# A change to a kernel

A Trainium2 kernel in raw Bass. Each change is traced through the code before it is run; then its result is given, and at the end why.

## The inputs

From the reference program:

~~~python
D_MODEL = 1024
BATCH = 1
SEQ = 256
DEPTH = 2
N_META = 16
NORM_EPS = 1e-6
RWKV_HEADS = 8
RWKV_HEAD_DIM = 64
RWKV_WIDTH = RWKV_HEADS * RWKV_HEAD_DIM
LORA_W = 64
LORA_A = 64
LORA_G = 128
RWKV_IN = 3 * RWKV_WIDTH + LORA_W + LORA_A + LORA_G
GN_EPS = 64e-5
LRU_BLOCKS = 8
LRU_BLOCK = 64
LRU_WIDTH = LRU_BLOCKS * LRU_BLOCK
CONV_WIDTH = 4
LRU_C = 8.0
EVEN_IN = RWKV_IN + 2 * LRU_WIDTH
EVEN_MIX = RWKV_WIDTH + LRU_WIDTH
GLA_HEADS = 4
GLA_DK = 128
GLA_DV = 256
GLA_KEY_WIDTH = GLA_HEADS * GLA_DK
GLA_VAL_WIDTH = GLA_HEADS * GLA_DV
GLA_LORA = 16
GLA_TAU = 16.0
GLA_CHUNK = 64
ODD_IN = 2 * GLA_KEY_WIDTH + 2 * GLA_VAL_WIDTH + GLA_LORA
N_GROUPS = 4
EXPERTS_PER_GROUP = 8
N_EXPERTS = N_GROUPS * EXPERTS_PER_GROUP
TOP_K = 2
EXPERT_FF = 256
N_EVEN = (DEPTH + 1) // 2
N_ODD = DEPTH // 2
kernel_name = 'hybrid_rwkv7_rglru_gla_hmoe'
~~~

The reference program's inputs, by name, type and shape:

~~~text
x: float32 [1, 256, 1024]
meta: float32 [16, 1024]
e_norm: float32 [1, 1024]
e_w_in: float32 [1, 1024, 2816]
e_mu: float32 [1, 1792]
e_decay0: float32 [1, 512]
e_decay_up: float32 [1, 64, 512]
e_iclr0: float32 [1, 512]
e_iclr_up: float32 [1, 64, 512]
e_gate_up: float32 [1, 128, 512]
e_k_k: float32 [1, 512]
e_k_a: float32 [1, 512]
e_r_k: float32 [1, 512]
e_ln_g: float32 [1, 512]
e_ln_b: float32 [1, 512]
e_conv_w: float32 [1, 4, 512]
e_conv_b: float32 [1, 512]
e_lru_wa: float32 [1, 8, 64, 64]
e_lru_ba: float32 [1, 512]
e_lru_wx: float32 [1, 8, 64, 64]
e_lru_bx: float32 [1, 512]
e_lru_lambda: float32 [1, 512]
e_w_out: float32 [1, 1024, 1024]
o_norm: float32 [1, 1024]
o_w_in: float32 [1, 1024, 3088]
o_g_up: float32 [1, 16, 512]
o_g_b: float32 [1, 512]
o_head_gain: float32 [1, 1024]
o_w_out: float32 [1, 1024, 1024]
m_norm: float32 [2, 1024]
m_w_group: float32 [2, 1024, 4]
m_b_group: float32 [2, 4]
m_w_router: float32 [2, 1024, 32]
m_b_router: float32 [2, 32]
m_w_gate: float32 [2, 32, 1024, 256]
m_w_up: float32 [2, 32, 1024, 256]
m_w_down: float32 [2, 32, 256, 1024]
final_norm: float32 [1024]
~~~

## The kernel

This version passes the check below. Parts that the changes do not touch are left out, as marked.

~~~python
from contextlib import ExitStack
import concourse.bass as bass
from concourse import mybir
ALU = mybir.AluOpType
ACT = mybir.ActivationFunctionType
AXX = mybir.AxisListType.X
F32 = mybir.dt.float32
BF16 = mybir.dt.bfloat16
I32 = mybir.dt.int32
U32 = mybir.dt.uint32
P = 128
D = 1024
KD = D // P
META = 16
SEQ = 256
T = META + SEQ
L = 64
NC = 5
TP = NC * L
PAD = TP - T
# ... lines 21 to 23 left out
O_IN = 3088
NE = 32
# ... lines 26 to 31 stand in the diff
TILES = [(META, P), (META + P, P), (0, META)]
PV = {}
# ... lines 34 to 38 left out
    _at += _rows
NPV = _at
# ... lines 41 to 47 stand in the diff
            return ctx.enter_context(nc.sbuf_tensor(name, shape, dt))
        def sem(name):
            return ctx.enter_context(nc.semaphore(name))
        ps = ctx.enter_context(nc.psum_tensor("ps", [P, 8, 512], F32))
        RA = sb("RA", [P, 12288])
        W = sb("W", [P, 21 * SLAB])
        U = sb("U", [P, 8192])
        hT = sb("hT", [P, KD, T])
        ident = sb("ident", [P, P])
# ... lines 57 to 59 left out
        before = sb("before", [P, P])
# ... lines 61 to 67 left out
        slam = sb("slam", [P, 8, 4])
        omka = sb("omka", [P, 4])
        epsb = sb("epsb", [P, 2])
# ... lines 71 to 78 stand in the diff
                n *= d
            v = W[:, first * SLAB:first * SLAB + n]
# ... lines 81 to 84 left out
        S = {}
        def s(name):
            if name not in S:
                S[name] = sem(name)
            return S[name]
# ... lines 90 to 98 left out
        X, XT, YY = (arr(i, NC, 4, L) for i in (3, 4, 5))
# ... lines 100 to 123 left out
        PT = arr(14, 3, 4, L)
# ... lines 125 to 129 left out
        sqG = arr(10, 8, T)
        elast = sb("elast", [P, 4, NC])
# ... lines 132 to 154 stand in the diff
        rsM = rt(T)
        LG = rt(3, NG + NE)
        BI = rt(NG + NE)
        gmax, gsum, v1, v2, w1, w2 = (rt(3) for _ in range(6))
        eg, ohg, sg4 = rt(3, NG), rt(3, NG), rt(3, NG)
# ... lines 160 to 177 stand in the diff
        @block.sync
        def _(sp):
            sp_passes = {-1: 0}
            for n, (t0, cnt) in enumerate(TILES):
                src = a["x"][0, t0 - META:t0 - META + cnt, :] if t0 else a["meta"]
                sp.dma_start(xtok[0:cnt, n, :], src).then_inc(s("ld_x"), 16)
            w_in = a["e_w_in"][0].rearrange("(p k) c -> p k c", k=KD)
            for g in range(11):
                if g >= 6:
                    sp.wait_ge(s("proj_done"), 2 * (g - 5))
                c0 = E_TILES[2 * g] * P
                sp.dma_start(wring[:, g % 6], w_in[:, :, c0:c0 + 2 * P]).then_inc(s(f"ld_w{g % 6}"), 16)
            sp.wait_ge(s("h_ready"), 5)
            sp.dma_start(wout, a["e_w_out"][0].rearrange("(k p) d -> p k d", p=P)).then_inc(s("ld_wout"), 16)
            def experts(y):
# ... lines 193 to 215 stand in the diff
            sp.wait_ge(s("pe_end"), 1)
            w_o = a["o_w_in"][0].rearrange("(p k) c -> p k c", k=KD)
            for g, (c0, w) in enumerate(O_GROUPS):
                if g >= 6:
                    sp.wait_ge(s("o_grp"), g - 5)
# ... lines 221 to 227 stand in the diff
            for n in range(2):
                sp.wait_ge(s("out_set"), n + 1)
                sp.dma_start(out[0, n * P:(n + 1) * P, :], yrow[:, n, 0, :]).then_inc(s("st_out"), 16)
            sp.wait_ge(s("st_out"), 32)
        @block.scalar
        def _(act):
            act_passes = {-1: 0}
            n_link = [0]
            def link(ins):
                n_link[0] += 1
                ins.then_inc(s("act_chain"), 1)
                act.wait_ge(s("act_chain"), n_link[0])
# ... lines 240 to 265 left out
            def evac(n):
                m = E_TILES[n]
                act.wait_ge(s("proj_done"), n + 1)
                src = ps[:, n % 4, 0:T]
                if 14 <= m < 18:
                    dst = xb[:, m - 14, 3:T + 3]
                elif m >= 18:
                    dst = gb[:, m - 18]
                else:
# ... lines 275 to 279 left out
                    dst = raw[:, i % 4, 1:T + 1]
# ... lines 281 to 339 left out
            for n in range(5 * NC):
                act.wait_ge(s("y_done"), n + 1)
                nc.scalar.activation(YY[:, n % NC], ps[:, 4 + n % 2, 0:256].rearrange("p (j v) -> p j v", j=4),
                                     ACT.Copy).then_inc(s("y_evac"), 1)
            for c in range(NC):
# ... lines 345 to 351 left out
                nc.scalar.activation(oT[:, :, c * L:(c + 1) * L], ps[:, 2, 0:256].rearrange("p (j v) -> p j v", j=4),
                                     ACT.Copy).then_inc(s("o_evac"), 1)
# ... lines 354 to 366 left out
            def experts(y):
                p0 = act_passes[y - 1]
# ... lines 369 to 371 left out
                act.dma_start(BI[:, 0:NG], a["m_b_group"][y:y + 1, :].broadcast_to([P, NG])).then_inc(s("ld_bi"), 16)
# ... lines 373 to 413 stand in the diff
            act.dma_start(gupO[:, :], a["o_g_up"][0]).then_inc(s("ld_gupO"), 16)
            norm(2, xnO, rsO, ("h_ready", 10))
            for n in range(29):
                act.wait_ge(s("oproj"), n + 1)
                b = ps[:, n % 4]
                if n == 0:
                    args = (gdT, b[0:16, 0:T], ACT.Copy)
                elif n < 5:
                    args = (qO[:, n - 1, PAD:TP], b[:, 0:T], ACT.Copy)
                elif n < 9:
                    args = (kO[:, n - 5, PAD:TP], b[:, 0:T], ACT.Copy)
                elif n < 21:
                    g, t = (n - 9) // 3, (n - 9) % 3
                    rows = 64 if t == 2 else P
                    args = (Vo[0:rows, t, g * 256:(g + 1) * 256], b[0:rows, 0:256], ACT.Copy)
                else:
                    args = (rr[:, n - 21], b[:, 0:T], ACT.Silu)
# ... lines 431 to 476 left out
        def _(pool):
            pool_passes = {-1: 0}
            n_link = [0]
            def link(ins):
                n_link[0] += 1
                ins.then_inc(s("pool_chain"), 1)
                pool.wait_ge(s("pool_chain"), n_link[0])
            def keep(dst, src, pattern, base, mult=1, op=ALU.is_ge):
                link(pool.affine_select(out=dst, in_=src, pattern=pattern, compare_op=op, fill=0.0, base=base,
                                        channel_multiplier=mult))
# ... lines 487 to 489 left out
            pool.sem_inc(s("consts"), 1)
# ... lines 491 to 500 left out
            for h in range(2):
                r = slice(64 * h, 64 * h + 64)
                for lev in range(6):
                    m = 1 << lev
                    nb = L // (2 * m)
                    dst = m_lev[r, lev, :].rearrange("p (b x r) -> p b x r", x=2, r=m)[:, :, 1, :]
                    one = ones[r, 0:nb * m].rearrange("p (b r) -> p b r", r=m)
                    keep(dst, one, [[-2 * m, nb], [0, m]], 0)
# ... lines 509 to 546 stand in the diff
        @block.tensor
        def _(pe):
# ... lines 549 to 559 left out
            pe.transpose(ps[:, 5, 0:NPV], pvr[0:NPV, :], ident[0:NPV, 0:NPV]).then_inc(s("pv_tr"), 1)
# ... lines 561 to 687 left out
            def out_proj(y):
                pe.wait_ge(s("ld_wout"), 16 * (y + 1))
                pe.wait_ge(s("mix_ready"), y + 1)
                for m in range(KD):
                    if m >= 4:
                        pe.wait_ge(s("res_add"), KD * y + m - 3)
# ... lines 694 to 701 left out
            def experts(y):
                p0 = pe_passes[y - 1]
# ... lines 704 to 722 left out
                for n, t in enumerate(terms):
                    for i, (lhs, rhs) in enumerate(t):
                        ins = pe.matmul(ps[:, 7, n * NE:(n + 1) * NE], lhs, rhs, start=(i == 0), stop=(i == len(t) - 1))
# ... lines 726 to 784 stand in the diff
                        pe.wait_ge(s("y_sum"), n + 1)
# ... lines 786 to 791 left out
                else:
                    pe.wait_ge(s("y_sum"), 4)
                    for n, (t0, cnt) in enumerate(TILES[:2]):
                        for k in range(KD):
# ... lines 796 to 801 stand in the diff
                return
# ... lines 803 to 806 left out
            for g, (c0, w) in enumerate(O_GROUPS):
# ... lines 808 to 817 left out
                for j, (rows, n, lhs, rhs) in enumerate(todo):
# ... lines 819 to 824 left out
                    if j == len(todo) - 1:
                        pe.wait_ge(s("oproj"), unit)
                        pe.sem_inc(s("o_grp"), 1)
# ... lines 828 to 883 left out
        def _(v):
            v_passes = {-1: 0}
            n_link = [0]
            def link(ins):
                n_link[0] += 1
                ins.then_inc(s("dve_chain"), 1)
                v.wait_ge(s("dve_chain"), n_link[0])
# ... lines 891 to 1039 left out
            for n in range(5 * NC):
# ... lines 1041 to 1047 left out
                tt(XT[:, c], XT[:, c], z[:, 1], ALU.subtract).then_inc(s("z_used"), 1)
                if lev < 5:
                    v.wait_ge(s("z_used"), n + 1)
                    v.sem_inc(s("x_set"), 1)
            v.wait_ge(s("pm_done"), NC)
            v.memset(ST, 0.0).then_inc(s("st_set"), 1)
            for c in range(NC):
# ... lines 1055 to 1058 left out
                tt(ST, STn, dlast[:, :, c:c + 1].to_broadcast([P, 4, L]), ALU.mult).then_inc(s("st_set"), 1)
# ... lines 1060 to 1066 left out
            for j in range(4):
                v.wait_ge(s("aux_evac"), 34 + j)
                link(v.reciprocal(root[:, j, 0:T], root[:, j, 0:T]))
                link(tt(oT[:, j, PAD:TP], oT[:, j, PAD:TP], root[:, j, 0:T], ALU.mult))
                link(v.tensor_scalar(oT[:, j, PAD:TP], oT[:, j, PAD:TP], col("ln_g", j), col("ln_b", j), ALU.mult, ALU.add))
# ... lines 1072 to 1083 stand in the diff
                for k in range(KD):
                    stt(out=dst[:, k], in0=hT[:, k], scalar=gains[:, gain, k:k + 1], in1=scratch,
                        op0=ALU.mult, op1=ALU.mult).then_inc(s("xn"), 1)
            def wide3(x, n):
# ... lines 1088 to 1101 stand in the diff
                for n, (_, cnt) in enumerate(TILES):
                    ins = tt(LG[0:cnt, n], ps[0:cnt, 6, n * 36:n * 36 + 36], BI[0:cnt], ALU.add)
                link(ins)
                link(v.tensor_reduce(gmax, LG[:, :, 0:NG], AXX, ALU.max))
                tt(eg, LG[:, :, 0:NG], wide3(gmax, NG), ALU.subtract).then_inc(s("route_in"), 1)
# ... lines 1107 to 1114 left out
                tt(w2, v2, v1, ALU.subtract).then_inc(s("route_in"), 1)
# ... lines 1116 to 1123 left out
                for o, oh in ((O1, oh1), (O2, oh2)):
                    for g in range(NG):
                        ins = tt(o[:, :, 8 * g:8 * g + 8], oh, ohg[:, :, g:g + 1].to_broadcast([P, 3, 8]), ALU.mult)
                link(ins)
                tt(AA, O1, O2, ALU.add).then_inc(s("A_set"), 1)
# ... lines 1129 to 1195 stand in the diff
                        continue
                    v.wait_ge(s(f"ld_y{n}"), 32 * (y + 1))
# ... lines 1198 to 1201 left out
            for i in range(5):
                v.wait_ge(s("h_tr"), i + 6)
                if i < 4:
                    t0 = TILES[i // 2][0]
                    k0 = 4 * (i % 2)
                    dst, src = hT[:, k0:k0 + 4, t0:t0 + P], ps[:, i, :].rearrange("p (k t) -> p k t", k=4)
                else:
                    dst, src = hT[:, :, 0:META], ps[:, 4, 0:P].rearrange("p (k t) -> p k t", k=8)
                tt(dst, dst, src, ALU.add).then_inc(s("h_ready"), 1)
# ... lines 1211 to 1220 left out
            v.sem_inc(s("opads"), 1)
# ... lines 1222 to 1226 left out
            v.tensor_tensor_scan(flat(CU), reset[:, :], flat(LA), 0.0, ALU.mult, ALU.add).then_inc(s("cu_set"), 1)
# ... lines 1228 to 1247 left out
            def pt_add(i):
                v.wait_ge(s("pt_done"), i + 1)
                mask = id64[:, :] if i == 0 else m_lev[:, 6 - i]
                for rows, sl, bk, n in ((slice(0, P), slice(0, 2), 2 * (i % 2), 8), (slice(0, 64), slice(2, 3), 2 * (i % 2) + 1, 4)):
                    dst = (PT if i == 0 else PTt)[rows, sl].rearrange("p s h t -> p (s h) t")
# ... lines 1253 to 1313 left out
def kernel(**inputs):
# ... lines 1315 to 1318 left out
    arrays, args = {}, {}
    for name in _INS:
        x = _np.ascontiguousarray(inputs[name])
# ... lines 1322 to 1329 stand in the diff
~~~

## The check

Each version is built for the chip and then run in the instruction-level simulator with its race detector on. The run must end, and the outputs must be finite and agree with the reference within bounds. A version can fail by a data race, a semaphore race, a deadlock, NaN or inf, wrong values, a read of memory that it has not written, or a refusal by the build. The simulator fills memory that was never written with NaN and refuses most reads of bytes that still belong to an earlier tile. The race detector takes semaphore waits and drains, with what follows from them, as order. Queue order serves between TensorE's matmuls and transposes, except in the row-tile case below; on another engine it does not order a compute instruction's write after an earlier compute instruction's read, whatever the distance. It also counts as data races, when nothing orders them, two engines on one PSUM bank and 32-partition quadrant, reads included; two matmuls from different row tiles of one tiling mode into one bank and quadrant; and two Pool instructions in which different Q7 cores both read or both write the same 16 partitions, the cores being counted from each operand's start partition. A wait on an engine's compute instruction covers its earlier compute instructions. Most reads of SBUF or PSUM bytes last written under another tensor's name are refused, padding included.

## Change 1, to the kernel above

~~~diff
--- before.py
+++ after.py
@@ -26,6 +26,7 @@
 NG = 4
 FF = 256
 NPAIR = NE // 2
+NIT = NPAIR // 2
 SLOTS = 64
 SLAB = 4 * TP
 FAR = 4096.0
@@ -41,7 +42,7 @@
 O_GROUPS = [(2048, 16), (0, 256), (256, 256), (512, 256), (768, 256)] + [(1024 + 256 * i, 256) for i in range(4)] \
     + [(2064 + 256 * i, 256) for i in range(4)]
 E_TILES = [14, 15, 16, 17, 18, 19, 20, 21, 12, 13, 4, 5, 6, 7, 0, 1, 2, 3, 8, 9, 10, 11]
-def program(nc, a, out, xn_dram, y_dram, upto=9):
+def program(nc, a, out, y_dram, upto=9):
     ctx = ExitStack()
     with ctx:
         def sb(name, shape, dt=F32):
@@ -71,8 +72,12 @@
         dlast = sb("dlast", [P, 4, NC])
         wr = sb("wr", [P, KD, NG + NE])
         np_i = sb("np_i", [P, 2], I32)
-        iota_i = sb("iota_i", [P, SLOTS], I32)
+        iota_b = sb("iota_b", [P, SLOTS], BF16)
+        rev = sb("rev", [P, 8])
+        lims = sb("lims", [P, 5])
         tok_i = sb("tok_i", [P, 3], I32)
+        tok_l = sb("tok_l", [P, 3], I32)
+        tokp = sb("tokp", [P, 2, 3])
         def arr(first, *dims):
             n = 1
             for d in dims:
@@ -132,23 +137,31 @@
         gupO = sb("gupO", [16, 4 * P])
         PLACE = {1: (0, 0), 2: (0, 1), 3: (1, 0), 4: (1, 1), 0: (2, 0)}
         slot_w = [RA[:, 0:12288].rearrange("p (e w) -> p e w", e=2), W[:, 0:12288].rearrange("p (e w) -> p e w", e=2)]
-        xrow = U[:, 0:3 * D].rearrange("p (t d) -> p t d", t=3)
-        yst = U[:, 0:2 * D].rearrange("p (s d) -> p s d", s=2)
-        xg = U[:, 3072:5120].rearrange("p (s d) -> p s d", s=2)
-        xgT = U[:, 5120:7168].rearrange("p (s k t) -> p s k t", s=2, k=KD)
-        sil, hid = U[:, 7168:7424], U[:, 7424:7680]
-        hidT = U[:, 7680:7936].rearrange("p (k t) -> p k t", k=2)
-        R = W[:, 12288:18432].rearrange("p (t e c) -> p t e c", t=3, e=NE)
+        xpart = U[:, 0:3072].bitcast(BF16).rearrange("p (t x d) -> p t x d", t=2, x=3)
+        xmeta = U[0:96, 3072:3584].bitcast(BF16)
+        xgT = U[:, 3584:5632].rearrange("p (k t) -> p k t", k=KD)
+        sil, hid = U[:, 5632:5888], U[:, 5888:6144]
+        hidT = U[:, 6144:6400].rearrange("p (k t) -> p k t", k=2)
+        Rb = U[:, 6400:6656].bitcast(BF16).rearrange("p (t c) -> p t c", t=2)
+        Rm = U[0:96, 6656:6784].bitcast(BF16)
+        tbs = U[:, 6784:6806].rearrange("p (b x) -> p b x", b=2)
+        sel = U[:, 6806:6814].rearrange("p (b x) -> p b x", b=2)
+        ix = U[:, 6816:6818]
+        inext, icur = (U[:, i:i + 2].bitcast(U32) for i in (6820, 6822))
+        wnext, wcur = U[:, 6824:6826], U[:, 6826:6828]
+        yst = W[:, 12288:14336].rearrange("p (s d) -> p s d", s=2)
+        rest = W[:, 14336:17408].rearrange("p (u d) -> p u d", u=6)
         yrow = W[:, 12288:18432].rearrange("p (t x d) -> p t x d", t=3, x=2)
         at = [18432]
         def rt(*dims, dt=F32):
             n = 1
             for d in dims:
                 n *= d
-            v = W[:, at[0]:at[0] + n]
-            at[0] += n
+            w = n if dt != BF16 else (n + 1) // 2
+            v = W[:, at[0]:at[0] + w]
+            at[0] += w
             if dt != F32:
-                v = v.bitcast(dt)
+                v = v.bitcast(dt)[:, 0:n]
             names = " ".join("abcd"[:len(dims)])
             return v.rearrange(f"p ({names}) -> p {names}", **{"abcd"[i]: d for i, d in enumerate(dims)}) \
                 if len(dims) > 1 else v
@@ -160,18 +173,9 @@
         pe4 = rt(3, NG, 8)
         el, oh1, oh2, s8 = (rt(3, 8) for _ in range(4))
         O1, O2, AA, WT, RM = (rt(3, NE) for _ in range(5))
-        cnt = rt(NE)
-        io = rt(SLOTS)
-        tokf = rt(3)
-        lims, cmp5 = rt(5), rt(5)
-        cmx = rt(1)
-        VV = rt(3, NPAIR, 6)
-        TB = rt(NPAIR, 6)
-        K2, WS, GI, SI = (rt(NPAIR) for _ in range(4))
-        GU, SU = rt(NPAIR, dt=U32), rt(NPAIR, dt=U32)
-        gc = [rt(1, dt=U32) for _ in range(2)]
-        sc = [rt(1, dt=U32) for _ in range(2)]
-        wc = [rt(1) for _ in range(2)]
+        RMx = rt(NE)
+        cmp5, cmx = rt(5), rt(1)
+        VV = rt(3, NPAIR, 12, dt=BF16)
         fnb = arr(0, D)
         fss = rt(2)
         assert at[0] <= 19 * SLAB
@@ -193,23 +197,27 @@
                 p0 = sp_passes[y - 1]
                 gate, up = (a[key][y].rearrange("e (p k) f -> p e (k f)", k=KD) for key in ("m_w_gate", "m_w_up"))
                 down = a["m_w_down"][y].rearrange("e (p k) d -> p e (k d)", k=2)
-                def pair(slot, i, uses):
-                    sp.wait_ge(s(f"wfree{slot}"), uses)
-                    sp.dma_start(slot_w[slot][:, :, 0:2048], gate[:, bass.ds(2 * i, 2), :]).then_inc(s(f"ld_gu{slot}"), 16)
-                    sp.dma_start(slot_w[slot][:, :, 2048:4096], up[:, bass.ds(2 * i, 2), :]).then_inc(s(f"ld_gu{slot}"), 16)
-                    sp.dma_start(slot_w[slot][:, :, 4096:6144], down[:, bass.ds(2 * i, 2), :]).then_inc(s(f"ld_d{slot}"), 16)
-                with sp.Fori(0, NPAIR // 2) as n:
+                def pair(slot, i, it):
+                    sp.wait_ge(s("gu_done"), 2 * it + slot + 1)
+                    sp.dma_start(slot_w[slot][:, :, 0:2048], gate[:, bass.ds(i, 2), :]).then_inc(s(f"ld_gu{slot}"), 16)
+                    sp.dma_start(slot_w[slot][:, :, 2048:4096], up[:, bass.ds(i, 2), :]).then_inc(s(f"ld_gu{slot}"), 16)
+                    sp.wait_ge(s("rows_done"), 2 * it + slot + 1)
+                    sp.dma_start(slot_w[slot][:, :, 4096:6144], down[:, bass.ds(i, 2), :]).then_inc(s(f"ld_d{slot}"), 16)
+                first = p0 * NIT
+                pair(0, 0, first)
+                sp.wait_ge(s("res_add"), KD * (y + 1))
+                pair(1, 2, first)
+                with sp.Fori(1, NIT) as n:
                     for slot in range(2):
-                        pair(slot, 2 * n + slot, n + p0 * (NPAIR // 2) + 1 + y)
+                        pair(slot, 4 * n + 2 * slot, n + first)
                 sp.wait_ge(s("npass"), y + 1)
                 passes = sp_passes[y] = sp.value_load(np_i[0:1, y:y + 1], min_val=1, max_val=5)
                 with sp.If(passes > 1):
                     with sp.Fori(1, passes) as q:
-                        with sp.Fori(0, NPAIR // 2) as n:
+                        with sp.Fori(0, NIT) as n:
                             for slot in range(2):
-                                pair(slot, 2 * n + slot, (q + p0) * (NPAIR // 2) + n + 1 + y)
+                                pair(slot, 4 * n + 2 * slot, (q + p0) * NIT + n)
             sp.wait_ge(s("proj_done"), 22)
-            sp.sem_inc(s("wfree0"), 1)
             experts(0)
             if upto < 2:
                 return
@@ -221,7 +229,6 @@
                 sp.dma_start(wring[:, g % 6, :, 0:w], w_o[:, :, c0:c0 + w]).then_inc(s(f"ld_w{g % 6}"), 16)
             sp.dma_start(wout, a["o_w_out"][0].rearrange("(k p) d -> p k d", p=P)).then_inc(s("ld_wout"), 16)
             sp.wait_ge(s("o_grp"), len(O_GROUPS))
-            sp.sem_inc(s("wfree0"), 1)
             experts(1)
             sp.wait_ge(s("pe_end"), 2)
             sp.dma_start(fnb, a["final_norm"].rearrange("(o d) -> o d", o=1).broadcast_to([P, D])).then_inc(s("ld_fn"), 16)
@@ -373,41 +380,63 @@
                 act.dma_start(BI[:, NG:], a["m_b_router"][y:y + 1, :].broadcast_to([P, NE])).then_inc(s("ld_bi"), 16)
                 for n, (t0, cnt) in enumerate(TILES):
                     act.wait_ge(s("row_tr"), 3 * y + n + 1)
+                    if n == 2:
+                        act.wait_ge(s("xm_set"), y + 1)
                     for hf in range(2):
-                        ins = nc.scalar.activation(xrow[0:cnt, n, hf * 512:(hf + 1) * 512], ps[0:cnt, 2 * n + hf, :], ACT.Copy)
-                    ins.then_inc(s("row_set"), 1)
-                    act.wait_ge(s("row_set"), 3 * y + n + 1)
-                    act.dma_start(xn_dram[t0:t0 + cnt, :], xrow[0:cnt, n, :]).then_inc(s("xn_st"), 16)
+                        src, c = ps[0:cnt, 2 * n + hf, :], slice(hf * 512, hf * 512 + 512)
+                        dst = xpart[:, n, 0, c] if n < 2 else xmeta[0:META, c]
+                        nc.scalar.activation(dst, src, ACT.Copy).then_inc(s("part1"), 1)
+                for n in range(3):
+                    for hf in range(2):
+                        act.wait_ge(s("rest1"), 6 * y + 2 * n + hf + 1)
+                        c = slice(hf * 512, hf * 512 + 512)
+                        dst = xpart[:, n, 1, c] if n < 2 else xmeta[32:32 + META, c]
+                        nc.scalar.activation(dst, rest[0:TILES[n][1], 2 * n + hf], ACT.Copy).then_inc(s("part2"), 1)
                 act.wait_ge(s("route_in"), 2 * y + 1)
                 nc.scalar.activation(eg, eg, ACT.Exp).then_inc(s("route_exp"), 1)
                 act.wait_ge(s("route_in"), 2 * y + 2)
                 nc.scalar.activation(w2, w2, ACT.Exp).then_inc(s("route_exp"), 1)
                 act.wait_ge(s("npass"), y + 1)
                 passes = act_passes[y] = act.value_load(np_i[0:1, y:y + 1], min_val=1, max_val=5)
-                act.wait_ge(s("xn_st"), 48 * (y + 1))
+                def gathered(it):
+                    act.wait_ge(s("g_done"), it + 1)
+                    for b in range(2):
+                        ins = nc.scalar.activation(xgT[:, 2 * b:2 * b + 2], ps[:, b, :].rearrange("p (k t) -> p k t", k=2),
+                                                   ACT.Copy)
+                    ins.then_inc(s("xga"), 1)
+                def tables(it):
+                    act.wait_ge(s("tb_done"), it + 1)
+                    nc.scalar.activation(tbs, ps[:, 5, 256:278].rearrange("p (b x) -> p b x", b=2), ACT.Copy) \
+                        .then_inc(s("tb_evac"), 1)
+                def step(it, more):
+                    for b in range(2):
+                        i = 2 * it + b
+                        act.wait_ge(s("gu_done"), i + 3)
+                        nc.scalar.activation(sil, ps[:, 4, 0:FF], ACT.Silu).then_inc(s("sil"), 1)
+                        if b == 1 and more:
+                            gathered(it + 1)
+                        if b == 0 and more:
+                            tables(it + 1)
+                        act.wait_ge(s("ht_done"), i + 1)
+                        nc.scalar.activation(hidT, ps[:, 5, 0:FF].rearrange("p (k t) -> p k t", k=2),
+                                             ACT.Copy).then_inc(s("hte"), 1)
+                        act.wait_ge(s("rows_done"), i + 3)
+                        act.wait_ge(s("idx_set"), i + 1)
+                        act.wait_ge(s(f"y_free{b}"), it + 1)
+                        nc.scalar.activation(yst[:, b, 0:512], ps[:, 6, :], ACT.Copy, scale=wcur[:, b:b + 1]) \
+                            .then_inc(s("ya"), 1)
                 with act.Fori(0, passes) as q:
-                    with act.Fori(0, NPAIR // 2) as n:
-                        for b in range(2):
-                            use = (q + p0) * (NPAIR // 2) + n
-                            i = 2 * use + b
-                            act.wait_ge(s("xt_done"), i + 1)
-                            nc.scalar.activation(xgT[:, b, 0:4], ps[:, 0, :].rearrange("p (k t) -> p k t", k=4),
-                                                 ACT.Copy).then_inc(s("xta"), 1)
-                            act.wait_ge(s("gu_done"), i + 1)
-                            nc.scalar.activation(sil, ps[:, 2, 0:FF], ACT.Silu).then_inc(s("sil"), 1)
-                            act.wait_ge(s("ht_done"), i + 1)
-                            nc.scalar.activation(hidT, ps[:, 3, 0:FF].rearrange("p (k t) -> p k t", k=2),
-                                                 ACT.Copy).then_inc(s("hte"), 1)
-                            act.wait_ge(s("rows_done"), i + 1)
-                            act.wait_ge(s(f"idx_set{b}"), use + 1)
-                            act.wait_ge(s(f"y_st{b}"), use * 16)
-                            nc.scalar.activation(yst[:, b, 0:512], ps[:, 4, :], ACT.Copy, scale=wc[b]) \
-                                .then_inc(s(f"ya{b}"), 1)
+                    tables((q + p0) * NIT)
+                    gathered((q + p0) * NIT)
+                    with act.Fori(0, NIT - 1) as n:
+                        step((q + p0) * NIT + n, True)
+                    step((q + p0) * NIT + NIT - 1, False)
                 act.wait_ge(s("scat"), y + 1)
                 for n, (t0, cnt) in enumerate(TILES):
                     for x in range(2):
                         act.dma_start(yrow[0:cnt, n, x, :], y_dram[x * T + t0:x * T + t0 + cnt, :]) \
                             .then_inc(s(f"ld_y{n}"), 16)
+            act.sem_inc(s("ya"), 1)
             experts(0)
             if upto < 2:
                 return
@@ -509,38 +538,34 @@
                     keep(dst, dst, [[2 * m, nb], [0, m]], m - 1, mult=-1)
                 dst = m_lev1n[r, :].rearrange("p (b x) -> p b x", x=2)[:, :, 0]
                 keep(dst, ones[r, 0:32], [[-2, 32]], -1, op=ALU.is_equal)
-            pool.iota(iota_i[:, :], [[1, SLOTS]], base=0, channel_multiplier=0)
+            for b in range(2):
+                pool.sem_inc(s(f"y_free{b}"), 1)
+            pool.iota(iota_b[:, :], [[1, SLOTS]], base=0, channel_multiplier=0, allow_small_or_imprecise_dtypes=True)
+            for i in range(8):
+                pool.memset(rev[:, i:i + 1], float(8 - i))
+            for i in range(5):
+                pool.memset(lims[:, i:i + 1], float(SLOTS * i))
             for n, (t0, _) in enumerate(TILES):
                 link(pool.iota(tok_i[:, n:n + 1], [[1, 1]], base=t0, channel_multiplier=1))
             pool.sem_inc(s("consts"), 1)
             def experts(y):
                 p0 = pool_passes[y - 1]
-                pool.wait_ge(s("res_add"), KD * (y + 1))
-                link(pool.memset(xg[:, :, :], 0.0))
                 pool.wait_ge(s("npass"), y + 1)
                 passes = pool_passes[y] = pool.value_load(np_i[0:1, y:y + 1], min_val=1, max_val=5)
-                pool.wait_ge(s("xn_st"), 48 * (y + 1))
-                last_row, last_out = pool.to_reg(T - 1), pool.to_reg(2 * T - 1)
+                last_out = pool.to_reg(2 * T - 1)
                 with pool.Fori(0, passes) as q:
-                    with pool.Fori(0, NPAIR // 2) as n:
-                        use = (q + p0) * (NPAIR // 2) + n
+                    with pool.Fori(0, NIT) as n:
+                        it = (q + p0) * NIT + n
                         for b in range(2):
-                            pool.wait_ge(s(f"idx_set{b}"), use + 1)
-                            pool.wait_ge(s("xt_done"), 2 * use)
+                            pool.wait_ge(s("ya"), 2 * it + b + 2)
+                            pool.wait_ge(s("yd"), 2 * it + b + 2)
                             pool.sem_inc(s("pool_go"), 1)
-                            pool.indirect_dma_start(out=xg[:, b, :], out_offset=None, in_=xn_dram,
-                                                    in_offset=bass.IndirectOffsetOnAxis(ap=gc[b], axis=0),
-                                                    bounds_check=last_row, oob_is_err=False).then_inc(s(f"xg_ld{b}"), 16)
-                        for b in range(2):
-                            pool.wait_ge(s(f"ya{b}"), use + 1)
-                            pool.wait_ge(s(f"yd{b}"), use + 1)
-                            pool.sem_inc(s("pool_go"), 1)
-                            pool.indirect_dma_start(out=y_dram, out_offset=bass.IndirectOffsetOnAxis(ap=sc[b], axis=0),
+                            pool.indirect_dma_start(out=y_dram, out_offset=bass.IndirectOffsetOnAxis(ap=icur[:, b:b + 1], axis=0),
                                                     in_=yst[:, b, :], in_offset=None,
                                                     bounds_check=last_out, oob_is_err=False).then_inc(s(f"y_st{b}"), 16)
-                for b in range(2):
-                    pool.wait_ge(s(f"y_st{b}"), (passes + p0) * (16 * NPAIR // 2))
-                pool.nop()
+                        for b in range(2):
+                            pool.wait_ge(s(f"y_st{b}"), it * 16 + 16)
+                            pool.sem_inc(s(f"y_free{b}"), 1)
                 pool.sem_inc(s("scat"), 1)
             for y in range(2 if upto >= 2 else 1):
                 experts(y)
@@ -726,59 +751,68 @@
                 ins.then_inc(s("rk_done"), 1)
                 pe.wait_ge(s("npass"), y + 1)
                 passes = pe_passes[y] = pe.value_load(np_i[0:1, y:y + 1], min_val=1, max_val=5)
-                pe.wait_ge(s("row_set"), 3 * y + 3)
-                with pe.Fori(0, passes) as q:
-                    pe.wait_ge(s("R_set"), q + p0 + 1)
-                    for i in range(NPAIR):
-                        for n, (_, cnt) in enumerate(TILES):
-                            ins = pe.matmul(ps[:, 6, i * 6:i * 6 + 6], R[0:cnt, n, 2 * i:2 * i + 2, :].rearrange(
-                                "p e c -> p (e c)"), VV[0:cnt, n, i, :], start=(n == 0), stop=(n == 2))
-                    ins.then_inc(s("tb_done"), 1)
-                    with pe.Fori(0, NPAIR // 2) as n:
+                pe.wait_ge(s("part2"), 6 * y + 6)
+                pe.wait_ge(s("part3"), 6 * y + 6)
+                def gather(it, n, ks):
+                    for k in ks:
+                        o = ps[:, k // 2, (k % 2) * 256:(k % 2) * 256 + 256]
+                        c = slice(k * P, (k + 1) * P)
+                        for t in range(2):
+                            for x in range(3):
+                                pe.matmul(o, xpart[:, t, x, c], Rb[:, t], start=(t == 0 and x == 0), stop=False)
+                        ins = pe.matmul(o, xmeta[:, c], Rm, start=False, stop=True)
+                    if ks[-1] == KD - 1:
+                        ins.then_inc(s("g_done"), 1)
+                    else:
                         for b in range(2):
-                            use = (q + p0) * (NPAIR // 2) + n
-                            i = 2 * use + b
-                            w = slot_w[b]
-                            pe.wait_ge(s(f"xg_ld{b}"), use * 16 + 16)
-                            pe.wait_ge(s("xta"), i)
-                            pe.wait_ge(s("xtd"), i)
-                            for k in range(KD):
-                                ins = pe.transpose(ps[:, k // 4, (k % 4) * P:(k % 4) * P + P],
-                                                   xg[:, b, k * P:(k + 1) * P], ident[:, :])
-                            ins.then_inc(s("xt_done"), 1)
-                            pe.wait_ge(s("xta"), i + 1)
-                            pe.wait_ge(s("xtd"), i + 1)
-                            pe.wait_ge(s(f"ld_gu{b}"), use * 32 + 32)
-                            pe.wait_ge(s("hid"), i)
-                            for k in range(KD):
+                            for t, cnt in ((0, P), (1, P), (2, META)):
+                                lhs = Rb[:, t, b * P:(b + 1) * P] if t < 2 else Rm[0:META, b * P:(b + 1) * P]
+                                ins = pe.matmul(ps[:, 5, 256 + 11 * b:267 + 11 * b], lhs, VV[0:cnt, t, bass.ds(2 * n + b, 1), 0:11]
+                                                .rearrange("p a x -> p (a x)"), start=(t == 0), stop=(t == 2))
+                        ins.then_inc(s("tb_done"), 1)
+                def step(it, n, more):
+                    for b in range(2):
+                        i = 2 * it + b
+                        w = slot_w[b]
+                        if b == 0:
+                            pe.wait_ge(s("xga"), it + 1)
+                            pe.wait_ge(s("xgd"), it + 1)
+                        pe.wait_ge(s(f"ld_gu{b}"), it * 32 + 32)
+                        for k in range(KD):
+                            for e in range(2):
+                                r = slice(64 * e, 64 * e + 64)
+                                gu = w[:, e, 0:4096].rearrange("p (x k f) -> p x k f", x=2, k=KD)
+                                ins = pe.matmul(ps[r, 4, :], xgT[:, k, b * P + 64 * e:b * P + 64 * e + 64], gu[:, :, k, :],
+                                                start=(k == 0), stop=(k == KD - 1))
+                        ins.then_inc(s("gu_done"), 1)
+                        if more:
+                            if b == 0:
+                                pe.wait_ge(s("R_set"), it + 2)
+                            gather(it + 1, n + 1, range(4 * b, 4 * b + 4))
+                        pe.wait_ge(s("hid"), i + 1)
+                        if more and b == 0:
+                            pe.wait_ge(s("tb_evac"), it + 2)
+                        for k in range(2):
+                            ins = pe.transpose(ps[:, 5, k * P:(k + 1) * P], hid[:, k::2], ident[:, :])
+                        ins.then_inc(s("ht_done"), 1)
+                        pe.wait_ge(s("hte"), i + 1)
+                        pe.wait_ge(s(f"ld_d{b}"), it * 16 + 16)
+                        pe.wait_ge(s("ya"), i + 1)
+                        pe.wait_ge(s("yd"), i + 1)
+                        for hf in range(2):
+                            for k in range(2):
                                 for e in range(2):
                                     r = slice(64 * e, 64 * e + 64)
-                                    gu = w[:, e, 0:4096].rearrange("p (x k f) -> p x k f", x=2, k=KD)
-                                    ins = pe.matmul(ps[r, 2, :], xgT[:, b, k, r], gu[:, :, k, :],
-                                                    start=(k == 0), stop=(k == KD - 1))
-                            ins.then_inc(s("gu_done"), 1)
-                            pe.wait_ge(s("hid"), i + 1)
-                            pe.wait_ge(s("hte"), i)
-                            for k in range(2):
-                                ins = pe.transpose(ps[:, 3, k * P:(k + 1) * P], hid[:, k::2], ident[:, :])
-                            ins.then_inc(s("ht_done"), 1)
-                            pe.wait_ge(s("hte"), i + 1)
-                            pe.wait_ge(s(f"ld_d{b}"), use * 16 + 16)
-                            if b == 0:
-                                pe.wait_ge(s("ya1"), use)
-                                pe.wait_ge(s("yd1"), use)
-                            else:
-                                pe.wait_ge(s("ya0"), use + 1)
-                                pe.wait_ge(s("yd0"), use + 1)
-                            for hf in range(2):
-                                for k in range(2):
-                                    for e in range(2):
-                                        r = slice(64 * e, 64 * e + 64)
-                                        dn = w[:, e, 4096 + k * D + hf * 512:4096 + k * D + hf * 512 + 512]
-                                        ins = pe.matmul(ps[r, 4 + hf, :], hidT[:, k, r], dn, start=(k == 0), stop=(k == 1))
-                            ins.then_inc(s("rows_done"), 1)
-                            pe.wait_ge(s("rows_done"), i + 1)
-                            pe.sem_inc(s(f"wfree{b}"), 1)
+                                    dn = w[:, e, 4096 + k * D + hf * 512:4096 + k * D + hf * 512 + 512]
+                                    ins = pe.matmul(ps[r, 6 + hf, :], hidT[:, k, r], dn, start=(k == 0), stop=(k == 1))
+                        ins.then_inc(s("rows_done"), 1)
+                with pe.Fori(0, passes) as q:
+                    pe.wait_ge(s("R_set"), (q + p0) * NIT + 1)
+                    gather((q + p0) * NIT, 0, range(0, 4))
+                    gather((q + p0) * NIT, 0, range(4, 8))
+                    with pe.Fori(0, NIT - 1) as n:
+                        step((q + p0) * NIT + n, n, True)
+                    step((q + p0) * NIT + NIT - 1, NIT - 1, False)
                 pe.sem_inc(s("pe_end"), 1)
                 if y == 0:
                     for n, (t0, cnt) in enumerate(TILES):
@@ -796,6 +830,8 @@
                             ins = pe.transpose(ps[:, 2 * n + k // 4, (k % 4) * P:(k % 4) * P + P],
                                                hT[:, k, t0:t0 + P], ident[:, :])
                         ins.then_inc(s("hr_done"), 1)
+            pe.sem_inc(s("gu_done"), 2)
+            pe.sem_inc(s("rows_done"), 2)
             out_proj(0)
             experts(0)
             if upto < 2:
@@ -1072,12 +1108,16 @@
                 link(tt(oT[:, j, PAD:TP], oT[:, j, PAD:TP], BV[:, j, PAD:TP], ALU.add))
                 ins = tt(mixT[:, j], oT[:, j, PAD:TP], GT[:, j, PAD:TP], ALU.mult)
             ins.then_inc(s("mix_ready"), 1)
+            link(v.tensor_scalar(tok_l[:, :], tok_i[:, :], 15, None, ALU.bitwise_and))
+            link(v.tensor_copy(tokp[:, 0], tok_i[:, :]))
+            link(v.tensor_copy(tokp[:, 1], tok_l[:, :]))
+            link(tt(tokp[:, 0], tokp[:, 0], tokp[:, 1], ALU.subtract))
+            v.sem_inc(s("yd"), 1)
             def res_add(y):
                 for m in range(KD):
                     v.wait_ge(s("res_done"), KD * y + m + 1)
                     tt(hT[:, m], hT[:, m], ps[:, m % 4, 0:T], ALU.add).then_inc(s("res_add"), 1)
                 v.wait_ge(s("res_add"), KD * (y + 1))
-                v.sem_inc(s("wfree1"), 1)
             def norm(i, gain, scratch, dst):
                 v.wait_ge(s("nrs"), i)
                 link(v.reciprocal(scratch, scratch))
@@ -1088,14 +1128,19 @@
                 return x.unsqueeze(2).to_broadcast([P, 3, n])
             def first_max(dst, src, top, n, tmp):
                 link(tt(tmp, src, wide3(top, n), ALU.is_equal))
-                for i in range(n):
-                    ins = v.tensor_scalar(tmp[:, :, i], tmp[:, :, i], float(n - i), None, ALU.mult)
-                link(ins)
+                link(tt(tmp, tmp, rev[:, 8 - n:].unsqueeze(1).to_broadcast([P, 3, n]), ALU.mult))
                 link(v.tensor_reduce(gsum, tmp, AXX, ALU.max))
                 link(tt(dst, tmp, wide3(gsum, n), ALU.is_equal))
             def experts(y):
                 p0 = v_passes[y - 1]
+                v.memset(xmeta, 0.0).then_inc(s("xm_set"), 1)
                 norm(2 * y + 1, 2 + y, rsM, xnE)
+                for n, (_, cnt) in enumerate(TILES):
+                    for hf in range(2):
+                        v.wait_ge(s("part1"), 6 * y + 2 * n + hf + 1)
+                        c = slice(hf * 512, hf * 512 + 512)
+                        one = xpart[:, n, 0, c] if n < 2 else xmeta[0:META, c]
+                        tt(rest[0:cnt, 2 * n + hf], ps[0:cnt, 2 * n + hf, :], one, ALU.subtract).then_inc(s("rest1"), 1)
                 v.wait_ge(s("lg_done"), y + 1)
                 v.wait_ge(s("ld_bi"), 32 * (y + 1))
                 link(v.memset(LG, 0.0))
@@ -1129,67 +1174,103 @@
                 link(tt(WT, O1, wide3(w1, NE), ALU.mult))
                 link(tt(pe4.rearrange("p t g e -> p t (g e)"), O2, wide3(w2, NE), ALU.mult))
                 link(tt(WT, WT, pe4.rearrange("p t g e -> p t (g e)"), ALU.add))
-                v.tensor_copy(io, iota_i[:, :])
-                v.tensor_copy(tokf, tok_i[:, :])
-                for i in range(5):
-                    ins = v.memset(lims[:, i:i + 1], float(SLOTS * i))
-                link(ins)
-                v.tensor_copy(VV[:, :, :, 0], wide3(tokf, NPAIR))
-                v.memset(VV[:, :, :, 1], 1.0)
-                v.tensor_copy(VV[:, :, :, 2:4], O2.rearrange("p t (i x) -> p t i x", x=2))
-                link(v.tensor_copy(VV[:, :, :, 4:6], WT.rearrange("p t (i x) -> p t i x", x=2)))
+                for n, (_, cnt) in enumerate(TILES):
+                    for hf in range(2):
+                        v.wait_ge(s("part2"), 6 * y + 2 * n + hf + 1)
+                        c = slice(hf * 512, hf * 512 + 512)
+                        two = xpart[:, n, 1, c] if n < 2 else xmeta[32:32 + META, c]
+                        three = xpart[:, n, 2, c] if n < 2 else xmeta[64:64 + META, c]
+                        tt(three, rest[0:cnt, 2 * n + hf], two, ALU.subtract).then_inc(s("part3"), 1)
+                pw = pe4.rearrange("p t g e -> p t (g e)")
+                cols = VV.rearrange("p t i x -> p (t i) x")
+                wt = WT.rearrange("p t (i x) -> p (t i) x", x=2)
+                w4 = pw.rearrange("p t (i x) -> p (t i) x", x=2)
+                o2 = O2.rearrange("p t (i x) -> p (t i) x", x=2)
+                for n in range(3):
+                    v.tensor_scalar(VV[:, n, :, 0], O2[:, n, 0:NPAIR], 0.0, tokp[:, 0, n:n + 1], ALU.mult, ALU.add)
+                    v.tensor_scalar(VV[:, n, :, 1], O2[:, n, 0:NPAIR], 0.0, tokp[:, 1, n:n + 1], ALU.mult, ALU.add)
+                v.memset(VV[:, :, :, 2], 1.0)
+                for x in range(2):
+                    v.tensor_copy(cols[:, :, 3 + 4 * x], o2[:, :, x])
+                    link(v.tensor_copy(cols[:, :, 4 + 4 * x], wt[:, :, x]))
+                    link(tt(w4[:, :, x], wt[:, :, x], cols[:, :, 4 + 4 * x], ALU.subtract))
+                    link(v.tensor_copy(cols[:, :, 5 + 4 * x], w4[:, :, x]))
+                    link(tt(cols[:, :, 6 + 4 * x], w4[:, :, x], cols[:, :, 5 + 4 * x], ALU.subtract))
                 v.wait_ge(s("rk_done"), y + 1)
                 link(v.tensor_reduce(cmx, ps[:, 7, 96:128], AXX, ALU.max))
                 link(stt(out=RM, in0=ps[:, 7, 0:96].rearrange("p (t e) -> p t e", t=3), scalar=1.0, in1=AA,
                          op0=ALU.add, op1=ALU.mult))
                 link(v.tensor_scalar(RM, RM, -1.0, None, ALU.add))
-                link(v.tensor_scalar(cmp5, lims, cmx, None, ALU.is_lt))
+                link(v.memset(RMx, -1.0))
+                for x in range(3):
+                    ins = v.tensor_copy(RMx[32 * x:32 * x + META], RM[0:META, 2])
+                link(ins)
+                link(v.tensor_scalar(cmp5, lims[:, :], cmx, None, ALU.is_lt))
                 link(v.tensor_reduce(cmx, cmp5, AXX, ALU.add))
                 v.tensor_copy(np_i[:, y:y + 1], cmx).then_inc(s("npass"), 1)
                 v.wait_ge(s("npass"), y + 1)
                 passes = v_passes[y] = v.value_load(np_i[0:1, y:y + 1], min_val=1, max_val=5)
-                with v.Fori(0, passes) as q:
-                    for n in range(3):
-                        ins = tt(R[:, n], io.unsqueeze(1).to_broadcast([P, NE, SLOTS]),
-                                 RM[:, n].unsqueeze(2).to_broadcast([P, NE, SLOTS]), ALU.is_equal)
-                    ins.then_inc(s("R_set"), 1)
-                    v.wait_ge(s("tb_done"), q + p0 + 1)
-                    v.tensor_scalar(RM, RM, float(-SLOTS), None, ALU.add).then_inc(s("tbl"), 1)
-                    v.tensor_copy(TB.rearrange("p i x -> p (i x)"), ps[:, 6, 0:6 * NPAIR]).then_inc(s("tbl"), 1)
-                    v.wait_ge(s("tbl"), (q + p0) * 6 + 2)
+                def onehot(n):
+                    for t in range(2):
+                        tt(Rb[:, t].rearrange("p (e c) -> p e c", e=4), iota_b[:, :].unsqueeze(1).to_broadcast([P, 4, SLOTS]),
+                           RM[:, t, bass.ds(4 * n, 4)].unsqueeze(2).to_broadcast([P, 4, SLOTS]), ALU.is_equal)
+                    tt(Rm.rearrange("p (e c) -> p e c", e=4), iota_b[0:96, :].unsqueeze(1).to_broadcast([96, 4, SLOTS]),
+                       RMx[0:96, bass.ds(4 * n, 4)].unsqueeze(2).to_broadcast([96, 4, SLOTS]), ALU.is_equal) \
+                        .then_inc(s("R_set"), 1)
+                def gathered(it):
+                    v.wait_ge(s("g_done"), it + 1)
+                    for b in range(2):
+                        ins = v.tensor_copy(xgT[:, 4 + 2 * b:6 + 2 * b], ps[:, 2 + b, :].rearrange("p (k t) -> p k t", k=2))
+                    ins.then_inc(s("xgd"), 1)
+                def tables(it):
+                    v.wait_ge(s("tb_evac"), it + 1)
                     for h in range(2):
                         r = slice(64 * h, 64 * h + 64)
-                        v.tensor_copy(K2[r], TB[r, :, 2 + h])
-                        v.tensor_copy(WS[r], TB[r, :, 4 + h])
-                    stt(out=GI, in0=TB[:, :, 1], scalar=-FAR, in1=TB[:, :, 0], op0=ALU.mult, op1=ALU.add) \
-                        .then_inc(s("tbl"), 1)
-                    v.wait_ge(s("tbl"), (q + p0) * 6 + 3)
-                    v.tensor_scalar(GI, GI, FAR, None, ALU.add).then_inc(s("tbl"), 1)
-                    v.wait_ge(s("tbl"), (q + p0) * 6 + 4)
-                    v.tensor_copy(GU, GI)
-                    stt(out=SI, in0=K2, scalar=float(T), in1=GI, op0=ALU.mult, op1=ALU.add).then_inc(s("tbl"), 1)
-                    v.wait_ge(s("tbl"), (q + p0) * 6 + 5)
-                    v.tensor_copy(SU, SI).then_inc(s("tbl"), 1)
-                    with v.Fori(0, NPAIR // 2) as n:
-                        use = (q + p0) * (NPAIR // 2) + n
-                        for b in range(2):
-                            v.wait_ge(s("tbl"), (q + p0) * 6 + 6)
-                            v.wait_ge(s(f"xg_ld{b}"), use * 16)
-                            v.wait_ge(s(f"y_st{b}"), use * 16)
-                            v.tensor_copy(gc[b], GU[:, bass.ds(2 * n + b, 1)])
-                            v.tensor_copy(sc[b], SU[:, bass.ds(2 * n + b, 1)])
-                            v.tensor_copy(wc[b], WS[:, bass.ds(2 * n + b, 1)]).then_inc(s(f"idx_set{b}"), 1)
-                        for b in range(2):
-                            i = 2 * use + b
-                            v.wait_ge(s("xt_done"), i + 1)
-                            v.tensor_copy(xgT[:, b, 4:8], ps[:, 1, :].rearrange("p (k t) -> p k t", k=4)) \
-                                .then_inc(s("xtd"), 1)
-                            v.wait_ge(s("sil"), i + 1)
-                            tt(hid, sil, ps[:, 2, FF:2 * FF], ALU.mult).then_inc(s("hid"), 1)
-                            v.wait_ge(s("rows_done"), i + 1)
-                            v.wait_ge(s(f"idx_set{b}"), use + 1)
-                            v.tensor_scalar(yst[:, b, 512:1024], ps[:, 5, :], wc[b], None, ALU.mult) \
-                                .then_inc(s(f"yd{b}"), 1)
+                        v.tensor_copy(sel[r], tbs[r, :, 3 + 4 * h:7 + 4 * h])
+                    tt(ix, tbs[:, :, 0], tbs[:, :, 1], ALU.add).then_inc(s("tbl"), 1)
+                    v.wait_ge(s("tbl"), it * 6 + 1)
+                    stt(out=ix, in0=tbs[:, :, 2], scalar=-FAR, in1=ix, op0=ALU.mult, op1=ALU.add).then_inc(s("tbl"), 1)
+                    v.wait_ge(s("tbl"), it * 6 + 2)
+                    stt(out=ix, in0=sel[:, :, 0], scalar=float(T), in1=ix, op0=ALU.mult, op1=ALU.add).then_inc(s("tbl"), 1)
+                    v.tensor_reduce(wnext, sel[:, :, 1:4], AXX, ALU.add)
+                    v.wait_ge(s("tbl"), it * 6 + 3)
+                    v.tensor_scalar(ix, ix, FAR, None, ALU.add).then_inc(s("tbl"), 1)
+                    v.wait_ge(s("tbl"), it * 6 + 4)
+                    v.tensor_copy(inext, ix).then_inc(s("tbl"), 1)
+                def step(it, n, more):
+                    if more:
+                        v.wait_ge(s("g_done"), it + 1)
+                        onehot(n + 1)
+                    for b in range(2):
+                        v.wait_ge(s(f"y_free{b}"), it + 1)
+                        if b == 0:
+                            v.wait_ge(s("tbl"), it * 6 + 5)
+                        v.tensor_copy(icur[:, b:b + 1], inext[:, b:b + 1])
+                        v.tensor_copy(wcur[:, b:b + 1], wnext[:, b:b + 1]).then_inc(s("idx_set"), 1)
+                    v.wait_ge(s("idx_set"), 2 * it + 2)
+                    v.tensor_copy(ix, ix).then_inc(s("tbl"), 1)
+                    for b in range(2):
+                        i = 2 * it + b
+                        v.wait_ge(s("sil"), i + 1)
+                        tt(hid, sil, ps[:, 4, FF:2 * FF], ALU.mult).then_inc(s("hid"), 1)
+                        if b == 1 and more:
+                            gathered(it + 1)
+                        if b == 0 and more:
+                            v.wait_ge(s("tbl"), it * 6 + 6)
+                            tables(it + 1)
+                        v.wait_ge(s("rows_done"), i + 3)
+                        v.tensor_scalar(yst[:, b, 512:1024], ps[:, 7, :], wcur[:, b:b + 1], None, ALU.mult) \
+                            .then_inc(s("yd"), 1)
+                with v.Fori(0, passes) as q:
+                    onehot(0)
+                    tables((q + p0) * NIT)
+                    gathered((q + p0) * NIT)
+                    with v.Fori(0, NIT - 1) as n:
+                        step((q + p0) * NIT + n, n, True)
+                    step((q + p0) * NIT + NIT - 1, NIT - 1, False)
+                    v.tensor_scalar(RM, RM, float(-SLOTS), None, ALU.add)
+                    v.tensor_scalar(RMx, RMx, float(-SLOTS), None, ALU.add).then_inc(s("rank_set"), 1)
+                    v.wait_ge(s("rank_set"), q + p0 + 1)
                 for n, (t0, cnt) in enumerate(TILES):
                     if y == 1 and n == 2:
                         v.wait_ge(s(f"ld_y{n}"), 32 * (y + 1))
@@ -1322,8 +1403,7 @@
         arrays[f"in_{name}_dram"] = x
         args[name] = nc.dram_tensor(f"in_{name}_dram", x.shape, mybir.dt.from_np(x.dtype), kind="ExternalInput").ap()
     out = nc.dram_tensor("out_0_dram", (1, SEQ, D), F32, kind="ExternalOutput").ap()
-    xn_rows = nc.dram_tensor("xn_rows", (T, D), F32).ap()
     y_rows = nc.dram_tensor("y_rows", (2 * T, D), F32).ap()
-    program(nc, args, out, xn_rows, y_rows)
+    program(nc, args, out, y_rows)
     r = _run(nc, [arrays], core_ids=[0])
     return r.results[0]["out_0_dram"]
~~~

### Trace

1. The hunks in order.
- Constants: `NIT = 8`. The `xn_dram` argument goes.
- New SBUF: `iota_b` (bf16), `rev`, `lims`, `tok_l`, `tokp`.
- Views of U: `xpart`, `xmeta` (96 partitions), `xgT`, `sil`, `hid`, `hidT`, `Rb`, `Rm`, `tbs`, `sel`, `ix`, `inext`, `icur`, `wnext`, `wcur`. Views of W: `yst`, `rest`.
- `rt` sizes bf16. `RMx` and a bf16 `VV` replace the tables.
- SP: `pair` waits on `gu_done` and `rows_done` instead of `wfree`.
- ACT: bf16 splits (`part1`, `part2`), `gathered`, `tables`, `step`.
- Pool: the gather DMA goes; `y_free0/1` appear.
- PE: the gather becomes one-hot matmuls into banks 0-3, with tables in bank 5, gate/up in bank 4 and down in banks 6-7.
- DVE: `rest`, the third part, `VV`, `RMx`, and `onehot`/`tables`/`step`.

2. Do the seeded counters line up? `pe.sem_inc(s("gu_done"), 2)` and the same for `rows_done`. SP trip 0 waits for 1 and 2, met by the seed. Trip 1 slot 0 waits for 3, which is i=0's gate/up. The last trip of pass 0, it=7 slot 1, waits for 16, which is i=13, the previous user of slot 1. `rows_done` counts alike. `ya` and `yd` are seeded 1: PE i=0 waits for 1, and Pool waits for `2 * it + b + 2`, so 2 for i=0. The counts agree.

3. Can SP load slot 1 over live W? `sp.wait_ge(s("res_add"), KD * (y + 1))` stands before `pair(1, 2, first)`, replacing the removed `wfree1` increment. The removed `wfree0` increments leave no `wfree` wait in the new `pair`. The indices 0, 2, then 4n and 4n+2, are expert pairs. Nothing is stranded.

4. Do ACT and DVE collide on the row banks? ACT reads bank 2n+hf and increments `part1`; DVE waits `6 * y + 2 * n + hf + 1` before reading that same bank. DVE's read of bank 0 may overlap ACT's read of bank 1, a different bank. PE's gather into banks 0-3 waits for `part2` and `part3` at 6y+6, and both follow `rest1`. Separated.

5. Bank 5 holds tables at columns 256:278 and transposes at 0:256. At b=0, PE writes tables for it+1 after `hte` of the previous i was waited on. ACT evacuates them (`tb_evac`), and PE waits `it + 2` on that before its transposes. On trip 0 that is 2: one from the prologue and one from the step. DVE reads `tbs` in SBUF, not the bank. As to accumulation bits, the Trainium skill's PSUM page says a `first_mm` clears the whole bank on the written quadrants; each 256-column or 11-column group finishes before the next starts, so no open sum is lost. The two gate/up halves are on different quadrants.

6. Are `Rb` and `Rm` overwritten while PE reads? `onehot(n+1)` waits `g_done` at it+1, attached to the last gather matmul; the tables are issued before it. For a new pass, the last `gathered` waited on the final `g_done`. PE's next use waits `R_set` at it+2, or at (q+p0)*8+1 for a pass start. Ordered.

7. `xgT`: ACT's `gathered(it+1)` runs at b=1 after `gu_done >= 2*it+4`, so both gate/ups are done. DVE's half waits for `g_done` at it+2, issued later than those matmuls. PE's next gate/up waits `xga` and `xgd`. Ordered.

8. `tbl` per trip: 5 in `tables`, 1 from `v.tensor_copy(ix, ix)`, total 6. Trip 0 waits 1..5, then 6 before `tables(1)`, which waits 7. In the last step `tables` is absent; the `rank_set` wait covers the sixth increment. `inext` and `wnext` are rewritten only after `idx_set >= 2*it+2`. ACT's rewrite of `tbs` follows PE's wait for the next `R_set`, which DVE issued after reading it. No stale index.

9. `icur`, `wcur` and `yst`: DVE waits `y_free{b}` at it+1. Pool raises it after `y_st{b}` reaches `it * 16 + 16`, itself after `ya` and `yd`. Each scatter has its own slot semaphore, so the DMA page's warning about two DMAs sharing one is heeded.

10. Values. `xmeta` is zeroed by DVE before ACT and DVE write rows 0:16, 32:48 and 64:80. `RMx` is -1 elsewhere, so `Rm` is zero on the padding rows. Token numbers split into a multiple of 16 up to 256 and a remainder below 16, both exact in bf16. Three bf16 parts restore fp32 closely. Reads of unwritten bytes do not appear.

11. New operands against engine rules. Single-input moves such as `v.tensor_copy(RMx[32 * x:32 * x + META], RM[0:META, 2])` change quadrant between input and output only. The two-input ones need care. The third-part subtraction is:
`two = xpart[:, n, 1, c] if n < 2 else xmeta[32:32 + META, c]`
`three = xpart[:, n, 2, c] if n < 2 else xmeta[64:64 + META, c]`
`tt(three, rest[0:cnt, 2 * n + hf], two, ALU.subtract)`.
For n=0 and n=1 both inputs start at partition 0. For n=2, `cnt` = 16: in0 is `rest[0:16, 4]` in W, starting at partition 0. in1 is `xmeta[32:48, c]`; `xmeta = U[0:96, ...]` starts at partition 0 of U, so in1 starts at partition 32. W and U are both SBUF. The two SBUF inputs start in quadrants 0 and 1.

12. Is that allowed? The Trainium skill's VectorE page says that the compiler back end compares the start partitions of the SBUF inputs of `tensor_tensor` and refuses the instruction, error NCC_IBIR297, when they differ. It also says such an instruction can hang the chip with a later one reading through the second interface. `tt` is defined in left-out lines; its calls (out, in0, in1, op) read as a two-tensor VectorE instruction. The line is emitted unconditionally in `experts`, for hf=0 and 1 and for y=0 and 1. Nothing realigns `two`: ACT put the second part at rows 32:48 on purpose, for the 96-row contraction.

13. Do its siblings share this? `rest1`'s `tt` takes PSUM `ps[0:cnt]` and SBUF `xmeta[0:META]`, only one SBUF input, starting at 0. `onehot` has `iota_b[0:96]` and `RMx[0:96]`, both at 0. The `sel` copies have one input each. The `stt` calls on `ix` start at 0. So only the n=2 third-part subtraction, two per layer, breaks the rule.

14. Weighing. The semaphore counts, bank sharing and buffer reuse close on the printed lines. The mismatched start partitions of `rest[0:16]` and `xmeta[32:48]` are certain on every schedule and are met at the build, before any simulated run. The forecast is a refusal by the build; the remaining doubt is whether this build applies that comparison.

Verdict before the run: the build refuses it (chance of passing: 14 in 100).

### Result

The version passed the check.

## Why change 1 passed

A near version failed with a data race:

~~~text
RaceCondition: Single-core race (core 0)
WRITE(U) without proper synchronization with prior op WRITE(U) which is DVE instruction #293, but this WRITE is only synchronized with DVE instructions through #292.
Prior Instruction I-5200 : DVE Memset out=[dt.uint32@U_set+3072:[[8192, 96], [1, 512]]] mode=Const constant=0  update:S[dve_chain]++1
Current Instruction I-656 : ACT Activation wait:S[row_tr]>=3 out=[dt.bfloat16@U_set+6144:[[16384, 16], [1, 512]]] in=[dt.float32@ps_set+2048:[[4096, 16], [1, 512]], 0, 1, 0] func=ActivationFunctionType.Copy  update:S[part1]++1
~~~

From that version to this one:

~~~diff
--- before.py
+++ after.py
@@ -381,4 +381,6 @@
                 for n, (t0, cnt) in enumerate(TILES):
                     act.wait_ge(s("row_tr"), 3 * y + n + 1)
+                    if n == 2:
+                        act.wait_ge(s("xm_set"), y + 1)
                     for hf in range(2):
                         src, c = ps[0:cnt, 2 * n + hf, :], slice(hf * 512, hf * 512 + 512)
@@ -1132,6 +1134,6 @@
             def experts(y):
                 p0 = v_passes[y - 1]
+                v.memset(xmeta, 0.0).then_inc(s("xm_set"), 1)
                 norm(2 * y + 1, 2 + y, rsM, xnE)
-                link(v.memset(xmeta, 0.0))
                 for n, (_, cnt) in enumerate(TILES):
                     for hf in range(2):
@@ -1267,6 +1269,7 @@
                         step((q + p0) * NIT + n, n, True)
                     step((q + p0) * NIT + NIT - 1, NIT - 1, False)
-                    link(v.tensor_scalar(RM, RM, float(-SLOTS), None, ALU.add))
-                    link(v.tensor_scalar(RMx, RMx, float(-SLOTS), None, ALU.add))
+                    v.tensor_scalar(RM, RM, float(-SLOTS), None, ALU.add)
+                    v.tensor_scalar(RMx, RMx, float(-SLOTS), None, ALU.add).then_inc(s("rank_set"), 1)
+                    v.wait_ge(s("rank_set"), q + p0 + 1)
                 for n, (t0, cnt) in enumerate(TILES):
                     if y == 1 and n == 2:
~~~

The easiest break is the zero fill of `xmeta`. ACT writes `xmeta[0:META, c]` in the n=2 trip, and the memset covers all 96 partitions, so it must finish first. DVE now issues `v.memset(xmeta, 0.0).then_inc(s("xm_set"), 1)` before `norm`, and ACT has `act.wait_ge(s("xm_set"), y + 1)` before writing: 1 for y=0, 2 for y=1, one increment per layer.

In the near version the memset stood after `norm`, under `link`, whose `dve_chain` wait only DVE performs. The message names that pair: memset I-5200 (DVE #293) and ACT Activation I-656, which writes 16 partitions of the same bytes from bank 4 (n=2, hf=0). ACT's `row_tr` wait reached DVE only through #292, one instruction short. A memset landing late could also have erased first-part rows. Moving it ahead of `norm` likely puts it under `row_tr` too; the `xm_set` wait makes that explicit.

The deciding rule is the check's: a write by one engine over another's write needs a semaphore path.

The third-part subtraction with inputs in two quadrants remains in the passing version. The simulator pass settles nothing about it on a chip.

The trace in hindsight. Step 14 went wrong: it took the page's rule in step 12, "refuses the instruction, error NCC_IBIR297", as one that this check's build meets. The operands were read correctly: `rest[0:cnt, 2 * n + hf]` starts at partition 0 and `xmeta[32:32 + META, c]` at 32. The VectorE page says the compiler back end refuses such a `tensor_tensor`; this check's build accepted the kernel, so it did not make that refusal. Step 14 rightly called the mismatched start partitions "certain" and named the doubt whether this build applies the comparison, but still forecast the refusal.

By the same page's trn2 clause, the hf=0 and hf=1 instructions do not fit the hang model. The hf=1 instruction is held, because its in1 starts in quadrant 1 while the first SBUF input of hf=0 started in quadrant 0. The `v.tensor_scalar` into `VV` after it is held too, because its output starts in quadrant 0 while `three` started in quadrant 2. No run on a chip is shown. Step 12 mentioned the hang without applying this clause.

Step 10 said `xmeta` "is zeroed by DVE before ACT" without quoting the `xm_set` pair, and step 1 omitted that semaphore. The printed increment and wait showed the order.

To carry over. When a change zero-fills a buffer on one engine and another engine then fills part of it, find the semaphore the second engine waits on and check that its increment sits on the memset or on a later compute instruction of the same engine, or behind a wait or drain that covers the memset. Keep a compiler refusal stated on a page apart from what the check's own build is shown to refuse.
